# A change to a kernel

A Trainium2 kernel in raw Bass. Each change is traced through the code before it is run; then its result is given, and at the end why.

## The inputs

From the reference program:

~~~python
D_MODEL = 1024
BATCH = 1
SEQ = 1024
DEPTH = 1
DEC_BATCH = 8
DEC_SEQ = 1
PAST_LEN = 1024
PAGE_SIZE = 128
MIX_WIDTH = D_MODEL
HEAD_DIM = 64
CONV_A_WIDTH = MIX_WIDTH // 4
CONV_A_KERNEL = 31
H_DELTA = (3 * MIX_WIDTH) // (8 * HEAD_DIM)
H_FOX = (3 * MIX_WIDTH) // (8 * HEAD_DIM)
DELTA_WIDTH = H_DELTA * HEAD_DIM
FOX_WIDTH = H_FOX * HEAD_DIM
SHORT_CONV = 4
DELTA_CHUNK = 64
Q_BLOCK = 128
FORGET_BIAS_INIT = 2.0
D_FF = ((-(-8 * D_MODEL // 3) + 255) // 256) * 256
SPLITS = [
    CONV_A_WIDTH,
    2 * CONV_A_WIDTH,
    2 * CONV_A_WIDTH + 3 * DELTA_WIDTH,
    2 * CONV_A_WIDTH + 4 * DELTA_WIDTH,
    2 * CONV_A_WIDTH + 4 * DELTA_WIDTH + H_DELTA,
    2 * CONV_A_WIDTH + 4 * DELTA_WIDTH + 2 * H_DELTA,
    2 * CONV_A_WIDTH + 4 * DELTA_WIDTH + 2 * H_DELTA + 3 * FOX_WIDTH,
]
N_IN = SPLITS[-1] + H_FOX
kernel_name = 'hymba_conformer_gdn_fox_step'
~~~

The reference program's inputs, by name, type and shape:

~~~text
x_prompt: float32 [1, 1024, 1024]
x_sample: float32 [8, 1, 1024]
cache_k: float32 [1, 80, 128, 6, 64]
cache_v: float32 [1, 80, 128, 6, 64]
cache_logf: float32 [1, 80, 128, 6]
page_table: int32 [8, 8]
state_conv_a: float32 [1, 8, 30, 256]
state_conv_b: float32 [1, 8, 3, 1152]
state_delta: float32 [1, 8, 6, 64, 64]
w_in: float32 [1, 1024, 3218]
conv_a_w: float32 [1, 31, 256]
conv_a_b: float32 [1, 256]
ln_a_g: float32 [1, 256]
ln_a_b: float32 [1, 256]
conv_b_w: float32 [1, 4, 1152]
a_log: float32 [1, 6]
dt_bias: float32 [1, 6]
norm_b_g: float32 [1, 64]
f_bias: float32 [1, 6]
w_out: float32 [1, 1024, 1024]
g_pre_mix: float32 [1, 1024]
g_post_mix: float32 [1, 1024]
g_pre_ffn: float32 [1, 1024]
g_post_ffn: float32 [1, 1024]
w_gate: float32 [1, 1024, 2816]
w_up: float32 [1, 1024, 2816]
w_down: float32 [1, 2816, 1024]
~~~

## The kernel

This version passes the check below. Parts that the changes do not touch are left out, as marked.

~~~python
from contextlib import ExitStack
import concourse.bass as bass
import numpy as np
from concourse import mybir
F32 = mybir.dt.float32
F32R = mybir.dt.float32r
I32 = mybir.dt.int32
ALU = mybir.AluOpType
ACT = mybir.ActivationFunctionType
AX_X = mybir.AxisListType.X
P = 128
D = 1024
# ... lines 13 to 15 left out
KD = D // P
# ... lines 17 to 27 left out
DFF = 2816
NF = DFF // P
# ... lines 30 to 37 left out
NV = DW + 3 * H
# ... lines 39 to 51 left out
O_CONST = BASE
O_VTOK = O_CONST + 16640
O_PROJ = O_VTOK + 9 * NV * 4 + 24
O_H = O_PROJ + NPROJ * T * 4
O_W = O_H + 2 * KD * T * 4
O_END = 229344
COLS = KD * T * 4
# ... lines 59 to 72 left out
def semaphores(nc, ctx, *names):
    got = [nc.alloc_semaphore(n) for n in names]
# ... lines 75 to 113 left out
def fox_sample_tensors(nc, m):
    at = nc.alloc_sbuf_tensor_at
# ... lines 116 to 128 left out
    m.logf_in = nc.alloc_semaphore("fs_logf_in")
# ... lines 130 to 132 left out
    at = nc.alloc_sbuf_tensor_at
# ... lines 134 to 145 left out
def output_weights(nc, m):
    at = nc.alloc_sbuf_tensor_at
    far = O_H + COLS
    mid = O_PROJ + 2 * COLS
    m.o_first = (1, 2, 3, 0, 4, 5, 6, 7)
    in_first = 6
    lo_at = [far + KD * D * 4 + k * 4096 if k < in_first else mid + 16384 + (k - in_first) * 4096 for k in range(KD)]
# ... lines 153 to 157 left out
    m.o_in = [nc.alloc_semaphore(f"mo_o_in{k}") for k in range(KD)]
    m.o_hi_cut, m.o_lo_cut = nc.alloc_semaphore("mo_o_hi_cut"), nc.alloc_semaphore("mo_o_lo_cut")
# ... lines 160 to 173 left out
class RowNorm:
    def __init__(self, nc, ctx, tag, off):
        at = nc.alloc_sbuf_tensor_at
        self.sums, self.mean, self.root, self.work = [
            at(f"{tag}_{t}", [P, NC + 1], F32, offset=off + n * 64) for n, t in enumerate(("sums", "mean", "root", "work"))]
# ... lines 179 to 181 left out
    def square(self, act, src, junk, c, n):
        act.activation(junk, src, ACT.Square, accum_out=self.sums[0:n, c:c + 1]).then_inc(self.squared, 1)
# ... lines 184 to 186 left out
    def take_mean(self, dve, c, n, count=1, seen=None):
        dve.wait_ge(self.squared, c + count if seen is None else seen)
        dve.tensor_scalar(self.mean[0:n, c:c + count], self.sums[0:n, c:c + count], 1.0 / D, RMS_EPS, ALU.mult,
# ... lines 190 to 226 left out
class WeightRing:
    def __init__(self, nc, ctx, tag, off):
        at = nc.alloc_sbuf_tensor_at
        self.raw = [at(f"{tag}_raw{s}", [P, KD, P], F32, offset=off + s * 4096) for s in range(2)]
# ... lines 231 to 233 left out
def load_norm_rows(nc, m, h_hi, h_lo):
    with Phase(nc) as ctx:
        at = nc.alloc_sbuf_tensor_at
        tiles = NC + 1
        rows_of = lambda c: P if c < NC else NS
        tokens = lambda c: slice(c * P, c * P + rows_of(c))
        off = O_PROJ
        raw = at("wv_raw", [P, KD, NV], F32, offset=off)
# ... lines 242 to 252 left out
        next_in = [nc.alloc_semaphore(f"in_w_in{s}") for s in range(2)]
# ... lines 254 to 261 left out
        w_in = semaphores(nc, ctx, *[f"wv_in{k}" for k in range(KD)])
        w = m.w_in[0].rearrange("(k p) n -> p k n", p=P)
        with nc.Block() as block:
            @block.sync
            def _(sp):
# ... lines 267 to 274 left out
                sp.dma_start(raw[:, :, DW + H:NV], w[:, :, COL_BETA:COL_QC]).then_inc(gate_cols_in, 16)
                for k in range(KD):
                    sp.dma_start(raw[:, k, 0:DW + H], w[:, k, COL_VC:N_IN]).then_inc(w_in[k], 16)
# ... lines 278 to 281 left out
                for s in range(2):
                    sp.dma_start(ring.raw[s][:], w[:, :, s * P:(s + 1) * P]).then_inc(next_in[s], 16)
# ... lines 284 to 314 left out
            def _(act):
# ... lines 316 to 334 left out
                def cut_high(k):
                    act.wait_ge(w_in[k], 16)
                    act.copy(w_hi[:, k], raw[:, k]).then_inc(w_hi_cut, 1)
# ... lines 338 to 354 left out
                act.copy(ring.hi[0][:], ring.raw[0][:]).then_inc(next_cut, 1)
# ... lines 356 to 358 left out
            def _(dve):
# ... lines 360 to 376 left out
                def cut_low(k):
                    dve.wait_ge(w_hi_cut, k + 1)
                    dve.tensor_tensor(w_lo[:, k], raw[:, k], w_hi[:, k].bitcast(F32), ALU.subtract).then_inc(w_lo_cut, 1)
# ... lines 380 to 393 left out
                dve.tensor_tensor(ring.lo[0][:], ring.raw[0][:], ring.hi[0][:].bitcast(F32), ALU.subtract)
# ... lines 395 to 437 left out
def project_and_convolve(nc, m, h_hi, h_lo, begun):
    with Phase(nc) as ctx:
        at = nc.alloc_sbuf_tensor_at
        ring, w_in = begun
        ctx.own.extend(w_in)
        w = m.w_in[0].rearrange("(k p) n -> p k n", p=P)
# ... lines 444 to 450 left out
        chunk = lambda c: slice(c * P, (c + 1) * P) if c < NC else slice(T - P, T)
# ... lines 452 to 521 left out
        group = lambda g: slice(g * TG, (g + 1) * TG)
# ... lines 523 to 532 left out
        for j in range(6):
            slots[6 + j, 1] = [("sums", j)]
# ... lines 535 to 554 left out
        ON_DVE = ("sums", "inv", "spread", "mean", "a_sums", "a_spread", "gates", "cums", "gram")
# ... lines 556 to 565 left out
        with nc.Block() as block:
# ... lines 567 to 638 left out
            def _(pe):
                def fill(n):
# ... lines 641 to 667 left out
                    elif kind == "sums":
# ... lines 669 to 741 left out
                    elif kind == "gram":
                        b, = what
                        wait_emptied(pe, number["spread", 2 * PAIRS - 1, NG - 1])
                        for i in range(PAIRS):
                            for e in range(2):
                                rows, cols = slice(e * HD, (e + 1) * HD), slice(b * HD, (b + 1) * HD)
# ... lines 748 to 780 left out
            def _(act):
                def cut(s):
                    act.wait_ge(w_in[s % 2], 16 * (s // 2 + 1))
                    if s >= 2:
                        act.wait_ge(multiplied, s - 1)
                    act.copy(ring.hi[s % 2][:], ring.raw[s % 2][:]).then_inc(w_hi, 1)
# ... lines 787 to 796 left out
                def silu(j):
                    act.wait_ge(b_conv, j + 1)
                    act.activation(m.proj[:, T_QB + j], m.proj[:, T_QB + j], ACT.Silu).then_inc(silu_done, 1)
                    if j < 6:
                        act.wait_ge(silu_done, j + 1)
                        if j >= 2:
                            act.wait_ge(filled, number["sums", j - 2] + 1)
# ... lines 804 to 839 left out
                for s in range(1, N):
                    if s + 1 < N:
                        act.wait_ge(multiplied, s)
                        act.dma_start(ring.raw[(s + 1) % 2][:], w[:, :, column(s + 1):column(s + 1) + P]).then_inc(
                            w_in[(s + 1) % 2], 16)
                    if s - 1 < CONV[0] or s - 1 in QUERIES:
                        take(s - 1)
                    if s == 17:
                        wait_emptied(act, number["sums", 5])
# ... lines 849 to 868 left out
                    if s == 11:
                        wait_emptied(act, number["sums", 5])
# ... lines 871 to 922 left out
            def _(dve):
# ... lines 924 to 928 left out
                def cut(s):
                    dve.wait_ge(w_hi, s)
                    dve.tensor_tensor(ring.lo[s % 2][:], ring.raw[s % 2][:], ring.hi[s % 2][:].bitcast(F32),
# ... lines 932 to 975 left out
                def sums(j):
                    to = small[:, 0].rearrange("p (c n) -> p c n", c=CHUNKS)[:, :, 2 * j:2 * j + 2]
                    dve.tensor_scalar(to, empty("sums", j)[:, 0:2 * CHUNKS].rearrange("p (c n) -> p c n", c=CHUNKS), 1e-6,
                                      None, ALU.add).then_inc(emptied_dve, 1)
                def lower_inverse(g):
                    bank, n = empty("inv", g), 512 if g < 2 else NS
                    dve.wait_ge(inv_hi, g + 1)
                    cols = slice(g * 512, g * 512 + n)
# ... lines 984 to 997 left out
                dve.sem_inc(args, 1)
                dve.wait_ge(exps, 3)
                step(dve.tensor_scalar(ww[:], e[:], 1.0, None, ALU.add))
                dve.sem_inc(ones, 1)
# ... lines 1002 to 1012 left out
                dve.sem_inc(gates_done, 1)
# ... lines 1014 to 1020 left out
                for s in range(1, N):
# ... lines 1022 to 1035 left out
                    if 6 <= s <= 11:
                        sums(s - 6)
                    if s == 18:
                        for g in range(NG):
# ... lines 1040 to 1046 left out
                            dve.sem_inc(emptied_dve, 1)
                    if s == 20:
                        for g in range(NG):
                            bank, n = empty("a_spread", g), 512 if g < 2 else NS
                            cols = slice(g * 512, g * 512 + n)
# ... lines 1052 to 1055 left out
                            dve.sem_inc(emptied_dve, 1)
# ... lines 1057 to 1110 left out
                    if s == 19:
# ... lines 1112 to 1114 left out
                        dve.sem_inc(a_eps, 1)
# ... lines 1116 to 1122 left out
                    if s == 21:
                        dve.wait_ge(first_scaled, 1)
                        dve.wait_ge(multiplied, s)
                        for n in range(2):
# ... lines 1127 to 1133 left out
                            dve.sem_inc(emptied_dve, 1)
# ... lines 1135 to 1137 left out
def delta_rule(nc, m):
    with Phase(nc) as ctx:
        at = nc.alloc_sbuf_tensor_at
# ... lines 1141 to 1172 left out
        half = lambda e: slice(e * HD, (e + 1) * HD)
# ... lines 1174 to 1189 left out
        tokens = lambda c, n: slice(c * P + n // PAIRS * HD, c * P + n // PAIRS * HD + HD)
# ... lines 1191 to 1195 left out
        with nc.Block() as block:
# ... lines 1197 to 1218 left out
            def _(act):
# ... lines 1220 to 1250 left out
                act.sem_inc(decay_done, 1)
                act.sem_inc(q_exp_done, 1)
# ... lines 1253 to 1277 left out
            def _(pool):
# ... lines 1279 to 1314 left out
                pool.sem_inc(keep_ready, 1)
                pool.sem_inc(diff_added, 1)
                pool.sem_inc(beta_decayed, 1)
                pool.sem_inc(first_masked, 1)
                pool.sem_inc(tt_init, 1)
                pool.sem_inc(qd_ready, 1)
# ... lines 1321 to 1338 left out
            def _(dve):
# ... lines 1340 to 1342 left out
                dve.sem_inc(qk_done, 1)
                dve.sem_inc(lt_done, 1)
                dve.sem_inc(t_turned[0], 1)
# ... lines 1346 to 1461 left out
            def _(pe):
# ... lines 1463 to 1559 left out
                pe.sem_inc(gram_done, 1)
# ... lines 1561 to 1598 left out
def attend(nc, m):
    with Phase(nc) as ctx:
        at = nc.alloc_sbuf_tensor_at
# ... lines 1602 to 1656 left out
        half = lambda e: slice(e * HD, (e + 1) * HD)
        flat = lambda t: t.rearrange("p b g h -> p (b g h)")
        last_chunk = slice(T - P, T)
        wide = lambda g: slice(g * 512, (g + 1) * 512)
# ... lines 1661 to 1676 left out
        plan[1] = [("square", 1), ("top",), ("dx", 0), ("sums", 0)]
        plan[2] = [("square", 2), ("dx", 1), ("sums", 1)]
        plan[3] = [("dx", 2), ("sums", 2), ("den_sum",)]
# ... lines 1680 to 1684 left out
        plan[9] = [("tot", 0, 0), ("sums", 3)]
# ... lines 1686 to 1736 left out
        with nc.Block() as block:
            @block.sync
            def _(sp):
# ... lines 1740 to 1755 left out
                wait_filled(sp, ("sums", 2))
# ... lines 1757 to 1820 left out
            def _(pe):
# ... lines 1822 to 1833 left out
                def fill(n):
# ... lines 1835 to 1889 left out
                    elif kind == "sums":
# ... lines 1891 to 1974 left out
            def _(act):
# ... lines 1976 to 1980 left out
                def empty(n):
# ... lines 1982 to 1993 left out
                    elif kind == "o":
                        cols = slice(SEQ + NS // 2 * what[1], SEQ + NS // 2 * (what[1] + 1))
# ... lines 1996 to 2057 left out
            def _(dve):
# ... lines 2059 to 2085 left out
                def empty(n):
# ... lines 2087 to 2096 left out
                    elif kind == "top":
# ... lines 2098 to 2101 left out
                        dve.sem_inc(emptied_dve, 1)
# ... lines 2103 to 2117 left out
                    elif kind == "sums":
                        i = what[1]
                        if i < PAIRS:
                            into = small[:, 0, 0:NC * H].rearrange("p (c h) -> p c h", h=H)[:, :, 2 * i:2 * i + 2]
                            sums = bank[:, 0:2 * NC].rearrange("p (c e) -> p c e", e=2)
                        else:
                            into, sums = small[:, 0, NC * H:], bank[:, 0:H]
                        dve.tensor_scalar(into, sums, 1.0 / HD, RMS_EPS, ALU.mult, ALU.add).then_inc(small_ready, 1)
                        dve.wait_ge(small_ready, i + 1)
                        dve.sem_inc(emptied_dve, 1)
# ... lines 2128 to 2192 left out
def mix_and_feed(nc, m):
    with Phase(nc) as ctx:
        at = nc.alloc_sbuf_tensor_at
# ... lines 2196 to 2198 left out
        tokens = lambda c: slice(c * P, c * P + rows_of(c))
        rows_at = lambda p: rows_of(chunk_at[p])
        tokens_at = lambda p: tokens(chunk_at[p])
        group = lambda g: slice(g * TG, (g + 1) * TG)
        pairs = NF // 2
        TH = T // 2
        TQ = TH // 2
        KH = KD // 2
        BLOCK = KH * TH * 4
        STAT = KH * P * 4
        near, next_to, mid, far = O_PROJ, O_PROJ + COLS, O_PROJ + 2 * COLS, O_H + COLS
# ... lines 2210 to 2214 left out
        y_hi = [at(f"mo_y_hi{s}", [P, KD, P], F32R, offset=mid + s * 4096) for s in range(2)]
        buf = [at(f"mo_buf{s}", [P, D], F32, offset=mid + 8192 + s * 4096) for s in range(2)]
# ... lines 2217 to 2220 left out
        low, high = slice(0, KH), slice(KH, KD)
        first, second = slice(0, TH), slice(TH, T)
        own_hi = at("h2_own_hi", [P, KD, TH], F32R, offset=next_to)
        own_lo = at("h2_own_lo", [P, KD, TH], F32R, offset=next_to + 2 * BLOCK)
        t1_hi, t3_hi, t4_hi, b22_hi, t2_hi, t2_lo = [
            at(f"h2_{n}", [P, KH, TH], F32R, offset=far + k * BLOCK)
            for k, n in enumerate(("t1_hi", "t3_hi", "t4_hi", "b22_hi", "t2_hi", "t2_lo"))]
        t2 = at("h2_t2", [P, KH, TH], F32, offset=mid + 16384)
        moving = {1: (own_hi[:, low], own_lo[:, low]), 2: (own_hi[:, high], own_lo[:, high]),
                  3: (b22_hi, h2_lo[:, high, second]), 4: (t4_hi, h2_lo[:, high, first]),
                  5: (t1_hi, h2_lo[:, low, first]), 6: (t2_hi, t2_lo), 7: (t3_hi, h2_lo[:, low, second])}
        raw = [at(f"ff_raw{s}", [P, 2, KD, P], F32, offset=o) for s, o in enumerate((O_CONST + 512, near + 8 * STAT))]
        w_hi = [at(f"ff_w_hi{s}", [P, KH, P], F32R, offset=near + 2 * s * STAT) for s in range(4)]
        w_lo = [at(f"ff_w_lo{s}", [P, KH, P], F32R, offset=near + (2 * s + 1) * STAT) for s in range(4)]
        off = near + 8 * STAT + 8192
        quarter = [P, 2, TQ]
        s1 = [at(f"ff_s1_{s}", quarter, F32, offset=off + s * 2080) for s in range(2)]
        u2 = at("ff_u2", quarter, F32, offset=off + 2 * 2080)
        u3 = at("ff_u3", quarter, F32, offset=off + 3 * 2080)
# ... lines 2240 to 2245 stand in the diff
        t_sum = at("ff_t_sum", [P, 4, 2, TQ], F32, offset=O_VTOK)
        kept = far + 4 * BLOCK
        m_at = (O_CONST + 512, O_CONST + 512 + 4160, kept, kept + 4160)
        s_at = (O_VTOK + 8256, mid + 16384, kept + 8320, kept + 8320 + 4096)
        m_hi = [at(f"ff_m_hi{s}", [P, TH], F32R, offset=m_at[s]) for s in range(4)]
        m_raw = [at(f"ff_m_raw{s}", [P, TH], F32, offset=m_at[s] + 2080) for s in range(4)]
        m_lo = [at(f"ff_m_lo{s}", [P, TH], F32R, offset=m_at[s] + 2080) for s in range(4)]
        s_hi = [at(f"ff_s_hi{s}", [P, KH * P], F32R, offset=s_at[s]) for s in range(4)]
        s_lo = [at(f"ff_s_lo{s}", [P, KH * P], F32R, offset=s_at[s] + 2048) for s in range(4)]
        assert kept + 16512 <= far + 6 * BLOCK
        places = lambda base, count: [base + n * 2048 for n in range(count)]
        a11_at = places(mid + 20480, 2) + places(next_to, 9)
        a12_at = places(next_to + 9 * 2048, 7) + places(far, 4)
        a21_at = places(far + 4 * 2048, 11)
        a22_at = places(far + 15 * 2048, 1) + places(near, 10)
        blocks = [[at(f"ff_a{n}_{k}", [P, KH * P], F32, offset=o) for k, o in enumerate(offsets)]
                  for n, offsets in ((11, a11_at), (12, a12_at), (21, a21_at), (22, a22_at))]
        a11, a12, a21, a22 = blocks
        last_hi = [at(f"ff_last_hi{k}", [P, KH * P], F32R, offset=o) for k, o in enumerate(a11_at)]
        last_lo = [at(f"ff_last_lo{k}", [P, KH * P], F32R, offset=o) for k, o in enumerate(a22_at)]
        p_at = [m_at[2], m_at[3], m_at[0], m_at[1], s_at[2], s_at[3], s_at[0], s_at[1]]
        p_hi = [at(f"ff_p_hi{s}", [P, 260], F32R, offset=o) for s, o in enumerate(p_at)]
        p_raw = [at(f"ff_p_raw{s}", [P, 260], F32, offset=o + 2048) for s, o in enumerate(p_at)]
        p_lo = [at(f"ff_p_lo{s}", [P, 260], F32R, offset=o + 2048) for s, o in enumerate(p_at)]
        acc = at("ff_acc", [P, KD, T], F32, offset=O_H)
        x1_at = [near + (10 + 2 * n) * 2048 for n in range(3)] + [mid + n * 4096 for n in range(4)] + [
            far + 6 * BLOCK + n * 4096 for n in range(2)]
        x1 = [at(f"ff_x1_{c}", [P, D], F32, offset=x1_at[c]) for c in range(tiles)]
        scaled_rows = [at(f"ff_scaled{s}", [P, D], F32, offset=a21_at[2 * s]) for s in range(4)]
        junk = [at(f"ff_junk{s}", [P, D], F32, offset=o) for s, o in enumerate((a21_at[8], O_VTOK))]
        ff_g = at("ff_g", [P, D], F32, offset=O_VTOK + 4096)
        ps = ctx.enter_context(nc.psum_tensor("mf_ps", [P, 8, 512], F32))
        bank = lambda b: ps[:, b]
        rows_banks = lambda p: slice(2, 4) if p % 2 == 0 else slice(0, 2)
        turn_banks = lambda p: slice(6, 8) if p % 2 == 0 and p < tiles - 1 else slice(4, 6)
        wide = lambda b, n: ps[0:n, b].rearrange("p b n -> p (b n)")
# ... lines 2282 to 2293 stand in the diff
            if n == 1:
                return raw[u % 2][:, 0, low]
            if n == 2:
# ... lines 2297 to 2302 stand in the diff
        WIDE = 6 * pairs
        STEPS = WIDE + 2 * pairs
        pass_of = lambda j: (j - WIDE) // pairs
        columns_of = lambda j: (slice(256, TH), slice(0, 256))[pass_of(j)]
        width_of = lambda j: columns_of(j).stop - columns_of(j).start
        cut_through = lambda j: min(STEPS, j + 4 + max(0, min(3, j - WIDE + 1)))
        LEAD = 3
        parts = lambda j: 2 * (j + 1) if j < WIDE else WIDE + j + 1
        quarter_of = (lambda n: acc[:, n, 0:TH], lambda n: acc[:, n, TH:T],
                      lambda n: acc[:, KH + n, 0:TH], lambda n: acc[:, KH + n, TH:T])
        c11, c12, c21, c22 = quarter_of
        in_two = lambda t: t.rearrange("p (g n) -> p g n", g=2)
        in_banks = lambda n: ps[:, 2 * n:2 * n + 2, 0:TQ]
        end_order = (5, 6, 7, 8, 3, 4, 2, 0, 1)
        batches = ((5, 2, 2), (7, 2, 4), (3, 2, 6), (2, 1, 7), (0, 2, 9))
        turned_after = {67: 0, 68: 1, 72: 2, 73: 3, 79: 4, 80: 5, 84: 6}
        stats_after = {68: 0, 76: 1, 81: 2, 87: 3}
        LAST_TWO = (7, 8)
        known = [slice(0, 252), slice(252, 380)]
        tail = slice(380, TH)
        early = slice(0, 380)
        other = lambda j: slice(TH + j.start, TH + j.stop)
        (mix_g_in, ff_g_in, y_hi_cut, y_lo_cut, mixed, scaled, x1_done, h_done, turned, h2_done,
         own_hi_cut, own_lo_cut, t13_done, tail_done, t2_done, t4_done, moving_hi, moving_lo, b22_lo_cut) = semaphores(
            nc, ctx, *["mo_" + n for n in (
                "mix_g_in", "ff_g_in", "y_hi_cut", "y_lo_cut", "mixed", "scaled", "x1_done",
                "h_done", "turned", "h2_done", "own_hi_cut", "own_lo_cut", "t13_done", "tail_done", "t2_done", "t4_done",
# ... lines 2330 to 2335 stand in the diff
         u3_summed, c22_summed) = semaphores(
             nc, ctx, *["ff_" + n for n in (
                 "sum_ready", "w_hi_cut", "w_lo_cut", "multiplied", "s1_done", "u2_done", "u3_done", "c11_gated",
                 "c11_hidden", "c22_done", "c21_done", "c12_done", "gated", "hidden", "step_hi", "step_lo", "down_done",
                 "added", "end_turned", "end_scaled", "sums_set", "summed_pool", "summed_dve", "stored", "t_summed",
                 "t_stored", "s3_done", "s2_done", "s1_sum_done", "s4_done", "last_hi_cut", "last_lo_cut", "copied",
                 "u3_summed", "c22_summed")])
        w_in = semaphores(nc, ctx, "ff_w_in0", "ff_w_in1")
        hid_stored = semaphores(nc, ctx, "ff_hid_stored0", "ff_hid_stored1")
        step_in = semaphores(nc, ctx, *[f"ff_step_in{s}" for s in range(4)])
        block_in = semaphores(nc, ctx, *[f"ff_block_in{s}" for s in range(8)])
        pass_in = semaphores(nc, ctx, *[f"ff_pass_in{s}" for s in range(8)])
        x1_in = semaphores(nc, ctx, *[f"ff_x1_in{c}" for c in range(tiles)])
        g2 = m.cols_a[:, G_PRE_FFN:G_PRE_FFN + KD]
        by_k = lambda w: w[0].rearrange("(k p) n -> p k n", p=P)
        weights = (by_k(m.w_gate), by_k(m.w_up))
        feature = lambda i, f: i + f * pairs
        def own_block(j):
            k = j % pairs
            return (a11, a12, a21, a21, a11, a12)[j // pairs][k][:]
# ... lines 2356 to 2367 left out
        with nc.Block() as block:
            @block.sync
            def _(sp):
# ... lines 2371 to 2374 left out
                def load_w(u):
                    if u >= 2:
                        sp.wait_ge(w_lo_cut, place[u - 2, 3] + 1)
                    for f in range(2):
                        n = feature(u // 2, f)
                        sp.dma_start(raw[u % 2][:, f], weights[u % 2][:, :, n * P:(n + 1) * P]).then_inc(w_in[u % 2], 16)
# ... lines 2381 to 2390 left out
                def load_block(j):
                    f, half = ((0, 0), (1, 0), (0, 1), (1, 1))[j // pairs]
                    n = feature(j % pairs, f)
                    sp.dma_start(blocks[j // pairs][j % pairs][:], m.w_down[
                        0, n * P:(n + 1) * P, half * KH * P:(half + 1) * KH * P]).then_inc(block_in[j % 8], 16)
# ... lines 2396 to 2432 left out
                sp.wait_ge(w_lo_cut, place[NF - 2, 3] + 1)
# ... lines 2434 to 2439 left out
                sp.wait_ge(multiplied, place[NF - 1, 2] + 1)
# ... lines 2441 to 2455 left out
                for t, c in enumerate(end_order):
                    out = m.o_y_p[0, c * P:(c + 1) * P] if c < NC else m.o_y_s[:, 0]
                    if t == LAST_TWO[1]:
                        for part in range(2):
                            cols = slice(part * 512, (part + 1) * 512)
# ... lines 2461 to 2466 left out
                        sp.wait_ge(summed_pool, t + 1)
                    sp.dma_start(out, x1[c][0:rows_of(c)]).then_inc(stored, 16)
                sp.wait_ge(m.final_state_stored, 32)
                sp.wait_ge(stored, 16 * (tiles + 1))
            @block.gpsimd
            def _(pool):
                def low_differences(n):
                    j = known[n]
                    pool.tensor_tensor(h2[:, low, j], h2[:, low, other(j)], h2[:, low, j], ALU.subtract).then_inc(
                        t13_done, 1)
                    pool.wait_ge(t13_done, 2 * n + 1)
                    pool.tensor_tensor(h2[:, low, other(j)], h2[:, high, other(j)], h2[:, low, other(j)],
                                       ALU.subtract).then_inc(t13_done, 1)
                def weight_sums(u, half):
                    a = raw[u % 2]
                    if half == 0:
                        if u > 0:
                            pool.wait_ge(w_lo_cut, place[u - 1, 3] + 1)
                        pool.wait_ge(w_in[u % 2], 32 * (u // 2 + 1))
                        pool.tensor_tensor(sums[0][:], a[:, 1, low], a[:, 1, high], ALU.add).then_inc(sum_ready, 1)
# ... lines 2487 to 2493 stand in the diff
                    b11, b12, b21, b22 = [hid[i % 2][:, f, a] for f in range(2) for a in range(2)]
                    t1, t2_sum, t3, t4 = [t_sum[:, n] for n in range(4)]
                    pool.wait_ge(hidden, 3 * (i + 1))
                    pool.wait_ge(c11_hidden, i + 1)
                    if i >= 1:
                        pool.wait_ge(t_stored, 64 * i)
                    pool.tensor_tensor(t1, b12, b11, ALU.subtract).then_inc(t_summed, 1)
                    pool.tensor_tensor(t3, b22, b12, ALU.subtract).then_inc(t_summed, 1)
                    pool.wait_ge(t_summed, 4 * i + 1)
                    pool.tensor_tensor(t2_sum, b22, t1, ALU.subtract).then_inc(t_summed, 1)
                    pool.wait_ge(t_summed, 4 * i + 3)
                    pool.tensor_tensor(t4, t2_sum, b21, ALU.subtract).then_inc(t_summed, 1)
                pool.wait_ge(h2_done, 7)
                pool.wait_ge(own_lo_cut, 5)
                low_differences(0)
# ... lines 2509 to 2514 stand in the diff
                    if u + 1 < NF:
                        weight_sums(u + 1, 0)
                        weight_sums(u + 1, 1)
                    if u % 2 == 1:
                        i = u // 2
                        for n, (done, f, a) in enumerate(((c22_done, 1, 1), (c21_done, 1, 0), (c12_done, 0, 1))):
                            pool.wait_ge(done, u + 1)
                            pool.wait_ge(gated, 3 * i + n + 1)
                            part = hid[i % 2][:, f, a]
                            pool.tensor_tensor(part, part, rest[n][:], ALU.mult).then_inc(hidden, 1)
                        operand_sums(i)
                for n in range(KH):
                    pool.wait_ge(added, 4 * SIXTH + n + 1)
                    pool.tensor_tensor(c21(n), c21(n), c12(n), ALU.add).then_inc(u3_summed, 1)
                for n in range(KH):
                    pool.wait_ge(u3_summed, n + 1)
                    pool.wait_ge(added, 4 * FIFTH + n + 1)
                    pool.tensor_tensor(c22(n), c22(n), c21(n), ALU.add).then_inc(c22_summed, 1)
                for k in range(pairs):
                    pool.wait_ge(last_hi_cut, k + 1)
                    pool.tensor_tensor(last_lo[k][:], a22[k][:], last_hi[k][:].bitcast(F32), ALU.subtract).then_inc(
                        last_lo_cut, 1)
                for t, c in enumerate(end_order):
                    if t not in LAST_TWO:
                        n = rows_of(c)
                        pool.wait_ge(x1_in[c], 16)
                        pool.wait_ge(end_scaled, t + 1)
                        pool.tensor_tensor(x1[c][0:n], x1[c][0:n], scaled_rows[t % 4][0:n], ALU.add).then_inc(summed_pool, 1)
            @block.scalar
            def _(act):
                def cut_y(p):
                    n = rows_at(p)
                    if p >= 2:
                        act.wait_ge(mixed, p - 1)
                    act.copy(y_hi[p % 2][:, :, 0:n], m.yT[:, :, tokens_at(p)]).then_inc(y_hi_cut, 1)
                def cut_own(p):
                    c = chunk_at[p]
                    cols = slice(c * P, min((c + 1) * P, TH))
                    act.wait_ge(h2_done, p + 1)
                    act.copy(own_hi[:, :, cols], h2[:, :, cols]).then_inc(own_hi_cut, 1)
# ... lines 2555 to 2561 stand in the diff
                    act.copy(w_hi[q % 4][:], stationary(u, n)).then_inc(w_hi_cut, 1)
                def keep_first(u):
                    act.wait_ge(multiplied, place[u, 1] + 1)
                    if u >= 2:
                        act.wait_ge(u2_done, u - 1)
                    act.copy(s1[u % 2][:], in_ps(u, 1)).then_inc(s1_done, 1)
                def gate_first(u):
                    i = u // 2
                    act.wait_ge(multiplied, place[u, 2] + 1)
                    if i >= 2:
                        act.wait_ge(hid_stored[i % 2], 48 * (i // 2))
                        act.wait_ge(t_summed, 4 * (i - 1))
                    act.activation(hid[i % 2][:, 0, 0], in_ps(u, 2), ACT.Silu).then_inc(c11_gated, 1)
                def gate_rest(u, n):
                    done, f, a = ((c22_done, 1, 1), (c21_done, 1, 0), (c12_done, 0, 1))[n]
                    act.wait_ge(done, u + 1)
                    part = hid[u // 2 % 2][:, f, a]
                    act.activation(part, part, ACT.Silu).then_inc(gated, 1)
                def moving_part(to, src):
                    act.copy(to, src).then_inc(moving_hi, 1)
# ... lines 2582 to 2616 left out
                for p in range(tiles):
# ... lines 2618 to 2632 left out
                    if 2 <= p <= 6:
                        cut_own(p - 1)
                    if p in (4, 5, 6, 7):
                        cut_w(p - 4)
                cut_w(4)
                act.wait_ge(t2_done, 1)
                act.wait_ge(mixed, tiles)
                moving_part(t2_hi[:, :, early], t2[:, :, early])
                act.wait_ge(t13_done, 4)
                moving_part(t3_hi[:, :, early], h2[:, low, other(early)])
                act.wait_ge(t2_done, 2)
                moving_part(t2_hi[:, :, tail], t2[:, :, tail])
                cut_w(5)
                act.wait_ge(tail_done, 2)
                moving_part(t3_hi[:, :, tail], h2[:, low, other(tail)])
                gate_first(0)
                moving_part(t1_hi[:, :, early], h2[:, low, early])
                moving_part(t1_hi[:, :, tail], h2[:, low, tail])
                moving_part(b22_hi[:, :, early], h2[:, high, other(early)])
# ... lines 2652 to 2664 stand in the diff
                    if n == 2 and u % 2 == 0:
                        gate_first(u)
                    if u % 2 == 0 and n in (4, 3):
                        gate_rest(u, (4, 3).index(n))
                    if u % 2 == 1 and n in (1, 6) and n == (6 if u == 1 else 1):
                        gate_rest(u - 1, 2)
                    if u == NF - 1 and n in (5, 4):
                        cut_step((5, 4).index(n))
                cut_step(2)
                for j in range(STEPS):
                    if j == THIRD * pairs - 2:
                        for n in range(KH):
                            fifth_out(j + 1, n)
                    for ahead in range(cut_through(j - 1), cut_through(j)):
                        cut_step(ahead)
                    if j == SECOND * pairs - 1:
                        for n in range(KH):
                            copy_first(n)
                    if THIRD * pairs <= j < WIDE:
# ... lines 2684 to 2694 left out
            def _(dve):
# ... lines 2696 to 2705 left out
                def cut_own(p):
                    c = chunk_at[p]
                    cols = slice(c * P, min((c + 1) * P, TH))
# ... lines 2709 to 2711 left out
                def cut_w(q):
                    dve.wait_ge(w_hi_cut, q + 1)
                    dve.tensor_tensor(w_lo[q % 4][:], stationary(*tasks[q]), w_hi[q % 4][:].bitcast(F32),
                                      ALU.subtract).then_inc(w_lo_cut, 1)
# ... lines 2716 to 2718 left out
                def fourth(j):
                    dve.tensor_tensor(h2[:, high, j], h2[:, high, j], t2[:, :, j], ALU.subtract).then_inc(t4_done, 1)
                def second_sum(u):
# ... lines 2722 to 2725 left out
                    dve.tensor_tensor(u2[:], s1[u % 2][:], in_ps(u, 6), ALU.add).then_inc(u2_done, 1)
                def third_sum(u):
                    dve.wait_ge(multiplied, place[u, 7] + 1)
                    dve.wait_ge(u2_done, u + 1)
                    if u > 0:
                        dve.wait_ge(c22_done, u)
                    dve.tensor_tensor(u3[:], u2[:], in_ps(u, 7), ALU.add).then_inc(u3_done, 1)
# ... lines 2733 to 2738 left out
                def last_sum(u, n):
# ... lines 2740 to 2754 left out
                    dve.tensor_tensor(to, (u3 if n == 5 else u2)[:], in_ps(u, n), ALU.add).then_inc(
                        (c22_done, c21_done, c12_done)[k], 1)
# ... lines 2757 to 2792 left out
                def product_out(j, n):
# ... lines 2794 to 2801 left out
                    elif product == FIFTH:
                        dve.wait_ge(copied, KH + n + 1)
# ... lines 2804 to 2835 left out
                dve.memset(end.sums[:], 1.0).then_inc(sums_set, 1)
# ... lines 2837 to 2842 left out
                for p in range(tiles):
# ... lines 2844 to 2860 left out
                    if p in (4, 5, 6, 7):
                        cut_w(p - 4)
                dve.wait_ge(t13_done, 3)
                dve.wait_ge(mixed, tiles)
                dve.tensor_tensor(t2[:, :, early], h2[:, high, other(early)], h2[:, low, early], ALU.subtract).then_inc(
                    t2_done, 1)
                cut_w(4)
                turn(tiles - 1)
                moving_part(1, t2_lo[:, :, early], t2[:, :, early], t2_hi[:, :, early])
                dve.wait_ge(h2_done, tiles)
                dve.tensor_tensor(h2[:, low, tail], h2[:, low, other(tail)], h2[:, low, tail], ALU.subtract).then_inc(
                    tail_done, 1)
                dve.wait_ge(tail_done, 1)
                dve.tensor_tensor(t2[:, :, tail], h2[:, high, other(tail)], h2[:, low, tail], ALU.subtract).then_inc(
                    t2_done, 1)
                dve.tensor_tensor(h2[:, low, other(tail)], h2[:, high, other(tail)], h2[:, low, other(tail)],
                                  ALU.subtract).then_inc(tail_done, 1)
                moving_part(3, t2_lo[:, :, tail], t2[:, :, tail], t2_hi[:, :, tail])
                moving_part(2, h2_lo[:, low, other(early)], h2[:, low, other(early)], t3_hi[:, :, early])
                cut_w(5)
                moving_part(4, h2_lo[:, low, other(tail)], h2[:, low, other(tail)], t3_hi[:, :, tail])
                hide_first(1)
                moving_part(5, h2_lo[:, low, early], h2[:, low, early], t1_hi[:, :, early])
                moving_part(6, h2_lo[:, low, tail], h2[:, low, tail], t1_hi[:, :, tail])
# ... lines 2885 to 2890 stand in the diff
                dve.wait_ge(moving_hi, 7)
                j = other(early)
                dve.tensor_tensor(h2_lo[:, high, j], h2[:, high, j], b22_hi[:, :, early].bitcast(F32), ALU.subtract).then_inc(
# ... lines 2894 to 2910 stand in the diff
                        cut_step((5, 4).index(n))
                cut_step(2)
                for j in range(STEPS):
                    if j + 4 < WIDE:
                        sum_blocks(j + 4)
                    if j < WIDE and j % pairs == pairs - 2 and j // pairs != FIFTH:
                        for n in range(KH):
                            product_out(j + 1, n)
                    for ahead in range(cut_through(j - 1), cut_through(j)):
                        cut_step(ahead)
                    if j % pairs == pairs - 1 and (j >= WIDE or j // pairs == FIFTH):
                        for n in range(KH):
                            product_out(j, n)
                    if j == WIDE:
                        dve.wait_ge(ff_g_in, 16)
                    if j in stats_after:
                        stats(stats_after[j])
                weigh(LAST_TWO[0])
                c0, count, seen = batches[4]
                end.take_mean(dve, c0, P, count, seen)
# ... lines 2931 to 2933 left out
                sum_rows(LAST_TWO[0], slice(0, D))
                for part in range(2):
                    sum_rows(LAST_TWO[1], slice(part * 512, (part + 1) * 512))
            @block.tensor
            def _(pe):
                def mix(p):
# ... lines 2940 to 2944 left out
                    for step, k in enumerate(m.o_first):
# ... lines 2946 to 2948 left out
                        for i, (a, b) in enumerate(((hi, o_hi[:, k]), (hi, o_lo[k][:]), (lo, o_hi[:, k]))):
                            for s in range(2):
                                part = slice(s * 512, (s + 1) * 512)
# ... lines 2952 to 2959 left out
                    elif p >= 2:
                        pe.wait_ge(h2_done, p - 1)
                    for k in range(KD):
                        last = pe.transpose(columns(turn_banks(p))[:, k, 0:n], buf[p % 2][0:n, k * P:(k + 1) * P],
                                            m.ident[0:n, 0:n])
                    last.then_inc(turned, 1)
                def wait_banks(u, n):
                    if n == 1:
                        if u == 0:
                            pe.wait_ge(scaled, tiles - 1)
                            pe.wait_ge(own_lo_cut, 5)
                        elif u == 1:
                            pe.wait_ge(h2_done, tiles - 2)
                        elif u == 2 or u % 2 == 1:
                            pe.wait_ge(c11_gated, (u + 1) // 2)
                        else:
                            pe.wait_ge(c11_hidden, u // 2)
                    elif n == 2:
                        pe.wait_ge(s1_done, u + 1)
# ... lines 2979 to 2989 stand in the diff
                        if u == 0:
                            pe.wait_ge(c11_hidden, 1)
                        else:
                            pe.wait_ge(c12_done, u)
                    elif n == 4:
                        pe.wait_ge(u3_done, u + 1)
                    else:
                        pe.wait_ge(c22_done, u + 1)
                        if u == 0:
                            pe.wait_ge(moving_lo, 9)
                            pe.wait_ge(b22_lo_cut, 1)
                def product(q):
                    u, n = tasks[q]
                    pe.wait_ge(w_lo_cut, q + 1)
                    wait_banks(u, n)
                    into, (hi, lo) = in_ps(u, n), moving[n]
                    fresh, final = n in (1, 6, 7, 5), n not in (1, 7, 5)
                    if u == 0 and n in (6, 7, 5, 4):
                        for g in range(2):
                            pe.wait_ge(moving_lo, 2 * (6, 7, 5, 4).index(n) + g + 1)
                            for k in range(KH):
                                for i, (a, b) in enumerate(((w_hi, hi), (w_hi, lo), (w_lo, hi))):
                                    last = pe.matmul(into[:, g], a[q % 4][:, k], b[:, k, g * TQ:(g + 1) * TQ],
                                                     start=(fresh and k == 0 and i == 0), stop=(k == KH - 1 and i == 2),
# ... lines 3014 to 3016 left out
                    for k in range(KH):
                        for i, (a, b) in enumerate(((w_hi, hi), (w_hi, lo), (w_lo, hi))):
                            for g in range(2):
                                last = pe.matmul(into[:, g], a[q % 4][:, k], b[:, k, g * TQ:(g + 1) * TQ],
                                                 start=(fresh and k == 0 and i == 0), stop=(k == KH - 1 and i == 2),
                                                 skip_group_check=True)
                    last.then_inc(multiplied, 1)
                def wait_out(j, n):
                    before = j // pairs
                    if before == FIRST:
                        pe.wait_ge((c11_hidden, u2_done, c21_done, c12_done)[n], pairs if n == 0 else NF)
                    elif j < WIDE:
                        if before == THIRD:
                            pe.wait_ge(copied, KH + n + 1)
# ... lines 3031 to 3036 left out
                def wide_step(j):
                    k, s = j % pairs, j % 4
                    pe.wait_ge(step_lo, parts(j))
                    for n in range(KH):
# ... lines 3041 to 3048 left out
                def pass_step(j):
# ... lines 3050 to 3052 left out
                    for n in range(KH):
# ... lines 3054 to 3060 left out
                def end_turn(t):
                    c = end_order[t]
                    n = rows_of(c)
                    if t == 0:
                        pe.wait_ge(added, 4 * (THIRD + 1))
                        pe.wait_ge(c22_summed, KH)
# ... lines 3067 to 3084 left out
                for q in range(4, Q):
# ... lines 3086 to 3094 left out
def program(nc, m):
    at = nc.alloc_sbuf_tensor_at
    m.x1_dram = nc.dram_tensor("x1_rows", [T, D], F32).ap()
    m.c_dram = nc.dram_tensor("c_rows", [H * NC, P], F32).ap()
    m.ops_dram = nc.dram_tensor("hidden_operands", [7, NF // 2, P, T // 2], F32).ap()
    m.c_stored = nc.alloc_semaphore("c_stored")
    m.rows_dram = nc.dram_tensor("delta_rows", [2, 2, NC, 2 * PAIRS * HD], F32).ap()
    m.rows_stored = nc.alloc_semaphore("delta_rows_stored")
    m.rows_in = [nc.alloc_semaphore(f"delta_rows_in{s}") for s in range(2)]
    m.final_state_stored = nc.alloc_semaphore("final_state_stored")
    m.first_bias = [at(f"first_bias{e}", [P, SEQ], F32, offset=O_TAIL_KV + e * SEQ * 4) for e in range(2)]
    m.first_bias_in = nc.alloc_semaphore("first_bias_in")
# ... lines 3107 to 3146 left out
def build(nc, ins, outs):
    m = Mem()
    (m.x_prompt, m.x_sample, m.cache_k, m.cache_v, m.cache_logf, m.page_table, m.state_conv_a, m.state_conv_b,
     m.state_delta, m.w_in, m.conv_a_w, m.conv_a_b, m.ln_a_g, m.ln_a_b, m.conv_b_w, m.a_log, m.dt_bias, m.norm_b_g,
# ... lines 3151 to 3155 left out
_INS = ["x_prompt", "x_sample", "cache_k", "cache_v", "cache_logf", "page_table", "state_conv_a", "state_conv_b",
        "state_delta", "w_in", "conv_a_w", "conv_a_b", "ln_a_g", "ln_a_b", "conv_b_w", "a_log", "dt_bias", "norm_b_g",
# ... lines 3158 to 3182 left out
~~~

## The check

Each version is built for the chip and then run in the instruction-level simulator with its race detector on. The run must end, and the outputs must be finite and agree with the reference within bounds. A version can fail by a data race, a semaphore race, a deadlock, NaN or inf, wrong values, a read of memory that it has not written, or a refusal by the build. The simulator fills memory that was never written with NaN and refuses most reads of bytes that still belong to an earlier tile.

## Change 1, to the kernel above

~~~diff
--- before.py
+++ after.py
@@ -2240,6 +2240,7 @@
         assert off + 4 * 2080 <= next_to
         sums = [at(f"ff_sum{n}", [P, KH, P], F32, offset=mid + n * STAT) for n in range(4)]
         rest = [at(f"ff_rest{n}", quarter, F32, offset=mid + 8192 + n * 2080) for n in range(3)]
+        early_sum = at("ff_early_sum", [P, KH, P], F32, offset=mid + 8192 + 2 * 2080)
         hid_at = (far + 6 * BLOCK, mid + 16384)
         hid = [at(f"ff_hid{s}", [P, 2, 2, 2, TQ], F32, offset=hid_at[s]) for s in range(2)]
         assert far + 6 * BLOCK + 8256 <= O_END and mid + 16384 + 8256 <= O_H and 512 + 8192 <= 9472
@@ -2282,12 +2283,14 @@
         halves = lambda t: t.rearrange("p (a n) -> p a n", a=2)
         columns = lambda b: ps[:, b].rearrange("p b (k t) -> p (b k) t", k=4)
         end_banks = lambda t: slice(4 + 2 * (t % 2), 6 + 2 * (t % 2)) if t < 7 else slice(2 * t - 14, 2 * t - 12)
-        tasks = [(0, 1), (1, 1), (0, 2), (1, 2)] + [(u, n) for u in range(2) for n in (6, 7, 5, 4, 3)] + [
-            (u, n) for u in range(2, NF) for n in (1, 6, 2, 7, 5, 4, 3)]
+        tasks = [(0, 1), (1, 1), (0, 2), (1, 2), (0, 6), (0, 7), (0, 5), (1, 7), (0, 4), (0, 3), (1, 6), (1, 5), (1, 4),
+                 (1, 3)] + [(u, n) for u in range(2, NF) for n in (1, 6, 2, 7, 5, 4, 3)]
         place = {task: q for q, task in enumerate(tasks)}
         Q = len(tasks)
         BANKS = {1: 0, 2: 0, 6: 2, 7: 4, 4: 4, 5: 6, 3: 6}
-        banks_of = lambda u, n: slice(6, 8) if u == 1 and n in (1, 2) else slice(BANKS[n], BANKS[n] + 2)
+        BANKS_OF_SECOND = {1: 6, 2: 6, 6: 4, 7: 2, 4: 2, 5: 6, 3: 6}
+        first_bank = lambda u, n: (BANKS_OF_SECOND if u == 1 else BANKS)[n]
+        banks_of = lambda u, n: slice(first_bank(u, n), first_bank(u, n) + 2)
         in_ps = lambda u, n: ps[:, banks_of(u, n), 0:TQ]
         SUM_OF = {5: 0, 6: 1, 7: 2, 4: None, 3: 3, 1: None, 2: None}
         def stationary(u, n):
@@ -2297,6 +2300,8 @@
                 return raw[u % 2][:, 0, high]
             if n == 4:
                 return raw[u % 2][:, 1, high]
+            if (u, n) == (1, 7):
+                return early_sum[:]
             return sums[SUM_OF[n]][:]
         FIRST, SECOND, SEVENTH, SIXTH, FIFTH, THIRD = range(6)
         OPERAND = (0, 1, 5, 4, 3, 2, 6)
@@ -2330,6 +2335,7 @@
                 "moving_hi", "moving_lo", "b22_lo_cut")])
         x_in = semaphores(nc, ctx, *[f"mo_x_in{s}" for s in range(2)])
         x1_stored = semaphores(nc, ctx, *[f"mo_x1_stored{s}" for s in range(2)])
+        early_summed = nc.alloc_semaphore("ff_early_summed")
         (sum_ready, w_hi_cut, w_lo_cut, multiplied, s1_done, u2_done, u3_done, c11_gated, c11_hidden, c22_done, c21_done,
          c12_done, gated, hidden, step_hi, step_lo, down_done, added, end_turned, end_scaled, sums_set, summed_pool,
          summed_dve, stored, t_summed, t_stored, s3_done, s2_done, s1_sum_done, s4_done, last_hi_cut, last_lo_cut, copied,
@@ -2487,7 +2493,10 @@
                         pool.wait_ge(sum_ready, 4 * u + 1)
                         pool.tensor_tensor(sums[1][:], sums[0][:], a[:, 0, low], ALU.subtract).then_inc(sum_ready, 1)
                     else:
-                        pool.tensor_tensor(sums[2][:], a[:, 0, low], a[:, 1, low], ALU.subtract).then_inc(sum_ready, 1)
+                        if u == 1:
+                            pool.sem_inc(sum_ready, 1)
+                        else:
+                            pool.tensor_tensor(sums[2][:], a[:, 0, low], a[:, 1, low], ALU.subtract).then_inc(sum_ready, 1)
                         pool.wait_ge(sum_ready, 4 * u + 3)
                         pool.tensor_tensor(sums[3][:], a[:, 0, high], sums[1][:], ALU.subtract).then_inc(sum_ready, 1)
                 def operand_sums(i):
@@ -2509,6 +2518,8 @@
                 pool.wait_ge(mixed, tiles)
                 weight_sums(0, 0)
                 pool.wait_ge(h2_done, 8)
+                pool.wait_ge(w_in[1], 32)
+                pool.tensor_tensor(early_sum[:], raw[1][:, 0, low], raw[1][:, 1, low], ALU.subtract).then_inc(early_summed, 1)
                 low_differences(1)
                 weight_sums(0, 1)
                 for u in range(NF):
@@ -2555,7 +2566,9 @@
                 def cut_w(q):
                     u, n = tasks[q]
                     act.wait_ge(w_in[u % 2], 32 * (u // 2 + 1))
-                    if SUM_OF[n] is not None:
+                    if (u, n) == (1, 7):
+                        act.wait_ge(early_summed, 1)
+                    elif SUM_OF[n] is not None:
                         act.wait_ge(sum_ready, 4 * u + SUM_OF[n] + 1)
                     if q >= 4:
                         act.wait_ge(multiplied, q - 3)
@@ -2652,13 +2665,14 @@
                 cut_w(6)
                 moving_part(b22_hi[:, :, tail], h2[:, high, other(tail)])
                 cut_w(7)
+                cut_w(8)
                 act.wait_ge(t4_done, 1)
                 moving_part(t4_hi[:, :, early], h2[:, high, early])
                 act.wait_ge(t4_done, 2)
                 moving_part(t4_hi[:, :, tail], h2[:, high, tail])
                 for q in range(4, Q):
                     u, n = tasks[q]
-                    if 8 <= q + 3 < Q:
+                    if 9 <= q + 3 < Q:
                         cut_w(q + 3)
                     if n == 1:
                         keep_first(u)
@@ -2885,6 +2899,7 @@
                 cut_w(6)
                 second_sum(0)
                 cut_w(7)
+                cut_w(8)
                 dve.wait_ge(t2_done, 2)
                 fourth(early)
                 fourth(tail)
@@ -2894,17 +2909,21 @@
                     b22_lo_cut, 1)
                 moving_part(9, h2_lo[:, high, early], h2[:, high, early], t4_hi[:, :, early])
                 moving_part(10, h2_lo[:, high, tail], h2[:, high, tail], t4_hi[:, :, tail])
+                third_sum(0)
                 moving_part(8, h2_lo[:, high, other(tail)], h2[:, high, other(tail)], b22_hi[:, :, tail])
                 for q in range(5, Q):
                     u, n = tasks[q]
-                    if q + 3 < Q:
+                    if 9 <= q + 3 < Q:
                         cut_w(q + 3)
                     if n == 6:
                         second_sum(u)
+                        if u == 1:
+                            third_sum(u)
                     elif n == 2 and u % 2 == 1:
                         hide_first(u)
                     elif n == 7:
-                        third_sum(u)
+                        if u > 1:
+                            third_sum(u)
                     elif n in (5, 4, 3):
                         last_sum(u, n)
                     if u == NF - 1 and n in (5, 4):
@@ -2979,11 +2998,15 @@
                     elif n == 6:
                         if u == 0:
                             pe.wait_ge(scaled, tiles)
+                        elif u <= 2:
+                            pe.wait_ge(c21_done, u)
                         else:
                             pe.wait_ge(u2_done, u)
                     elif n == 7:
                         if u == 0:
                             pe.wait_ge(h2_done, tiles)
+                        elif u <= 2:
+                            pe.wait_ge(u2_done, u)
                         else:
                             pe.wait_ge(c21_done, u)
                     elif n == 5:
~~~

### Trace

1. Hunks in order.
 - `early_sum`: new F32 [P, KH, P] at mid + 12352, 2048 bytes.
 - `tasks`: (1,7) moves to q = 7, and the u = 1 order becomes 7, 6, 5, 4, 3. u = 1 gets banks 6 → 4, 7 → 2, 4 → 2, others 6.
 - `stationary`: (1,7) returns `early_sum`.
 - `early_summed`: new semaphore.
 - `weight_sums(1, 1)`: the Pool write of `sums[2]` becomes `pool.sem_inc(sum_ready, 1)`.
 - Pool: writes `early_sum` after `h2_done` 8 and `w_in[1]` 32.
 - ACT `cut_w`: (1,7) waits on `early_summed`. `cut_w(8)` is hoisted on ACT and DVE, and the loops start cutting at 9.
 - DVE: `third_sum(0)` is hoisted, and `third_sum(1)` follows `second_sum(1)`.
 - PE: new waits for n = 6 and n = 7 at u = 1 and 2.

2. Space of `early_sum`. It covers mid + 12352 to mid + 14400. `rest[2]` starts at the same byte, `buf[1]` covers mid + 12288 to mid + 16384, `sums` ends at mid + 8192 and t2 starts at mid + 16384. Can `buf[1]` still be in use? PE transposes `buf[p % 2]`; p = 7 is its last odd use, and tile 8 uses `buf[0]`. `pool.wait_ge(h2_done, 8)` covers the evacuation of p = 7, hence its transpose. Whether a DMA store also reads `buf[1]` is in omitted lines. `rest[2]` is c12 of u = 1, whose PSUM source is finished at q = 13. PE's product 7 waits `w_lo_cut` 8, so DVE's read of `early_sum` in `cut_w(7)` is complete before q = 13, and ACT's read precedes it through `w_hi_cut` 8. Closed on the printed lines.

3. Inputs of `early_sum`. `raw[1]` needs both feature loads, and `pool.wait_ge(w_in[1], 32)` provides 2 × 16. The reload of `raw[1]` waits for `w_lo_cut >= place[1,3] + 1 = 14`, after `cut_w(7)`. All operands are F32 in SBUF on Pool, which is legal. The ACT consumer waits `early_summed` 1, and DVE waits `w_hi_cut` 8. No unwritten read arises.

4. Cut ring. The order is 4:(0,6), 5:(0,7), 6:(0,5), 7:(1,7), 8:(0,4), 9:(0,3), 10:(1,6), 11:(1,5), 12:(1,4), 13:(1,3), 14:(2,1). ACT cuts 0 to 8 before its loop, then q = 6 gives 9; DVE likewise. No cut is doubled or lost. `cut_w(8)` refills slot 0 after `multiplied >= 5`. Does that wait close a cycle? Product 4 needs `w_lo_cut` 5, `scaled` 9 and `moving_lo` 2, all produced earlier on DVE and ACT. It does not. The last trip has q + 3 = Q - 1, as before.

5. PSUM. (0,6) is in bank 2. (1,7) goes to banks 2 and 3 after `u2_done` 1, whose reader has finished. (0,7) and (0,4) are in banks 4 and 5; (1,6) waits `c21_done` 1, which ends their last read. (1,5) in bank 6 waits `c12_done` 1, after (0,3). (1,4) accumulates on (1,7) in bank 2 after `u3_done` 2. Does anything clear its bits between q = 7 and q = 12? Products 8 to 11 use banks 4, 6, 4 and 6, so the bits stay set. (2,6) in bank 2 waits `c21_done` 2, and (2,7) in bank 4 waits `u2_done` 2, the read of (1,6). (3,6) and (3,7) use the old waits and banks. These all match the readers.

6. DVE arithmetic. `third_sum(0)` waits `multiplied` 6 and `u2_done` 1, both reachable, and PE (0,4) needs `u3_done` 1. Its place before `moving_part(8)` blocks nothing that (0,7) needs. At q = 6, 8 and 9 the three last sums of u = 0 run. At q = 10 `second_sum(1)` replaces u2 after those reads, and `third_sum(1)` sees `c22_done` 1 and `multiplied` 8. It then gives `u3_done` 2, which (1,4) needs. Later u at n = 7 is unchanged. `moving_lo` values 7 and 8 still belong to t4 and 9 to b22, and (1,7) uses t3 parts that (0,7) already waited for.

7. Counts of `sum_ready`. u = 0 ends at 4. For u = 1, `sums[0]` brings 5 and Pool waits 5. Then `sums[1]` is issued with `.then_inc(sum_ready, 1)`, meant as 6. The loop calls `weight_sums(1, 0)` and `weight_sums(1, 1)` back to back. The next Pool instruction is `pool.sem_inc(sum_ready, 1)`, meant as 7, followed by a wait for 7. The total is right, so nothing hangs and u = 2 starts at 8.

8. Is the order of those two increments held? No wait stands between the `sums[1]` subtraction and the `sem_inc`. The Trainium skill's PSUM page says a sequencer-only instruction waits only for earlier instructions to be dispatched, not completed, so its increment may fire while the engine instruction is in flight. The old line was an engine instruction whose increment came at its own completion. The kernel's DVE `sums` code places `dve.wait_ge(small_ready, i + 1)` before `dve.sem_inc(emptied_dve, 1)`; here no such wait exists.

9. Who waits on the value in question? ACT `cut_w(10)` is task (1,6), with `SUM_OF[6] = 1`, so it waits `sum_ready >= 4 + 1 + 1 = 6`. At 5, the early `sem_inc` can make 6 while Pool is still writing `sums[1]`. ACT then does `act.copy(w_hi[2][:], sums[1])` on bytes partly from u = 0. Does another ACT wait protect it? `multiplied >= 7` concerns products and `w_in[1]` is old, so neither orders Pool's write. Two different increments can meet this wait, and a conflicting access lies behind it.

10. The other consumers. `cut_w(11)` needs 5, from `sums[0]`, which Pool itself waited for. `cut_w(13)` needs 8, which requires every increment. Pool's wait for 7 needs both 6 and 7 and so covers `sums[1]`. `weight_sums(1, 0)` waits `w_lo_cut` 10, produced by DVE at q = 6, with no cycle. Only the wait for 6 is unsafe.

11. Weighing. Banks, ring slots, the shared bytes of `early_sum` and progress all close. The fault is structural: the unguarded `sem_inc` can satisfy `sum_ready >= 6` in place of the `sums[1]` completion. It should be reported first as a semaphore race, with a data race on `sums[1]` as its consequence. A pass remains possible only if `sem_inc` is treated as ordered behind Pool's completion.

Verdict before the run: it fails with a semaphore race (chance of passing: 14 in 100).

### Result

The version failed with a semaphore race.

~~~text
SemaphoreRace: Activation (I-12857) waits for semaphore $156 ff_sum_ready >= 6, which can be met by Pool (I-12243) (incremented it to 5), Pool (I-12245) (incremented it to 6) and also by Pool (I-12243) (incremented it to 5), Pool (I-12246) (incremented it to 7): on hardware the wait may pass after either.
~~~

## Trying a fix

Steps 8 and 9 found this fault: I-12245 is the `sums[1]` subtraction, I-12246 the new `pool.sem_inc(sum_ready, 1)`, and the Activation wait for 6 is `cut_w(10)`. A repair can order the `sem_inc` after the subtraction's completion on Pool, where both increments originate.

~~~diff
--- before.py
+++ after.py
@@ -2495,4 +2495,5 @@
                     else:
                         if u == 1:
+                            pool.wait_ge(sum_ready, 4 * u + 2)
                             pool.sem_inc(sum_ready, 1)
                         else:
~~~

At u = 1 Pool now waits for 6, reachable from the two subtractions alone, before it adds 7. The later increment is then ordered after both that `cut_w(10)` counts, so it cannot stand in for either. The totals 7 and 8 stay the same, and no other engine is needed for the wait, so no cycle arises. The remaining risk is a second fault in the reordered banks or the shared bytes of `early_sum`, some of whose other users are in left-out lines. Chance of passing: 83 in 100.

The patched version passed the check.

The pass confirms that one wait on Pool before the `sem_inc` closes the race; the patched version was not run on a chip. The patch cures the fault: the program itself now orders the increment to 7 after the subtraction's own. It gives up no part of the change, and the `sums[3]` subtraction already waited for 7, which needed both increments. The values 5, 6 and 7 in the message name the lines, since they are the first three increments of `sum_ready` at u = 1. The increment to 5 is that of `sums[0]`, which is an `ALU.add`; so the wait for 6 rests on one addition and one subtraction at u = 1, not on two subtractions.

## Why change 1 failed

The rule is the message's: different increments must not be able to meet one wait. The Trainium skill's PSUM page supplies the reason, since a sequencer-only instruction waits for dispatch and not for completion. Before the change, the increment after the `sums[1]` subtraction came from a Pool compute instruction at its own completion. By that page a chip could let ACT copy `sums[1]` while Pool still writes it (not run).

The trace in hindsight. The forecast before the first run was right. Steps 7 to 9 decided it: they took the values 5, 6, 7, saw no wait before the `sem_inc`, and found the ACT wait for 6 that the message names.

Step 10 holds: "Pool's wait for 7 needs both 6 and 7 and so covers `sums[1]`" is true, and so is the statement that `cut_w(13)` needs every increment, since 5 + 1 + 1 + 1 = 8.

Step 2 left open whether a store DMA still reads `buf[1]`, on left-out lines. The patched version keeps `early_sum` at that place and passed, so the simulator accepts it, along with the new banks, task order and `third_sum` places. None of this settles anything about the chip.

To carry over. When a compute instruction that carried an increment is replaced by a bare `sem_inc`, check each wait on that semaphore that does not count the `sem_inc`. Where each increment is 1, as here, the `sem_inc` must be ordered after the increments that the wait counts, or after the wait itself. The wait on Pool does the first; it is one repair and not the only one.
